# A change to a kernel

A Trainium2 kernel in Tile. Each change is traced through the code before it is run; then its result is given, and at the end why.

## The inputs

From the reference program:

~~~python
D_MODEL = 1024
BATCH = 1
SEQ = 512
DEPTH = 1
CHUNK = 64
N_PREV_CHUNKS = 8
BAND_CHUNKS = N_PREV_CHUNKS + 1
N_HEADS = 16
HEAD_DIM = 64
D_ATTN = N_HEADS * HEAD_DIM
D_CONV = D_MODEL
CONV_WIDTH = 3
MAX_REL = 256
D_FF = 4 * D_MODEL
N_BRANCHES = 2
EPS = 1e-6
NEG_INF = -1e30
DEPTH_2 = 2
F32 = jnp.float32
N_MIXERS = 4
GRID_W = 64
MEM_LEN = 256
NORM_EPS = 1e-6
ATT_HEADS = 16
ATT_KV_HEADS = 4
ATT_HEAD_DIM = D_MODEL // ATT_HEADS
ATT_Q_W = ATT_HEADS * ATT_HEAD_DIM
ATT_KV_W = ATT_KV_HEADS * ATT_HEAD_DIM
ROPE_THETA = 10000.0
WINDOW = 128
ATT_BLOCK = 128
NA_ROWS_MAX = 8
NA_COLS = 16
NA_QCOLS = 16
NA_KCOLS = NA_QCOLS + NA_COLS
X_HEADS = 4
X_HEAD_DIM = 128
X_W = X_HEADS * X_HEAD_DIM
HG_KEY_DIM = 128
HG_HEADS = D_MODEL // HG_KEY_DIM
HG_VAL_DIM = D_MODEL // HG_HEADS
HG_W = HG_HEADS * HG_KEY_DIM
HG_CHUNK = 16
SSM_INNER = 2 * D_MODEL
SSM_HEAD_DIM = 64
SSM_HEADS = SSM_INNER // SSM_HEAD_DIM
SSM_GROUPS = 8
SSM_HEADS_PER_GROUP = SSM_HEADS // SSM_GROUPS
def setup_inputs(seed=0):
    out = dict(first_inputs(seed))
    for name, value in second_inputs(seed + 1).items():
        if name != "x":
            out[name + "_2"] = value
    return out
def setup_inputs(seed=0):
    import zlib
    import numpy as np
    out = dict(_drawn_inputs(seed))
    spreads = {}
    factors = {'q_norm_g': 8.0,
     'k_norm_g': 8.0,
     'conv_b': 4.901,
     'b_gate': 8.0,
     'mem_norm_g_2': 4.602,
     'a_sink_2': 8.0,
     'b_lb_logits_2': 60.632,
     'ffn_conv_b_2': 4.283,
     'b_norm_g_2': 8.0}
    for name, (base, spread) in spreads.items():
        noise = np.random.default_rng([zlib.crc32(name.encode()), seed]).standard_normal(out[name].shape)
        drawn = base * np.exp(spread * noise) if base else spread * noise
        out[name] = jnp.asarray(drawn.astype(out[name].dtype))
    for name, factor in factors.items():
        out[name] = (out[name] * factor).astype(out[name].dtype)
    return out
~~~

## The kernel

This version passes the check below. Parts that the changes do not touch are left out, as marked.

~~~python
import math
from contextlib import ExitStack
import numpy as np
import concourse.bacc as bacc
import concourse.bass as bass
import concourse.tile as tile
from concourse import mybir
F32 = mybir.dt.float32
F32R = mybir.dt.float32r
I32 = mybir.dt.int32
U32 = mybir.dt.uint32
AF = mybir.ActivationFunctionType
ALU = mybir.AluOpType
PSUM = bass.MemoryType.PSUM
# ... lines 15 to 23 stand in the diff
RSQRT_MAGIC = 1597463007.0
DFF1 = 4096
DFF2 = 2816
NF2 = DFF2 // P
_COLS = {}
def _col(name, n):
    first = max((b for _, b in _COLS.values()), default=0)
# ... lines 31 to 44 left out
class Kernel:
    def __init__(self, ctx, tc, dram, dbg=None, stages=3):
        self.tc = tc
        self.nc = tc.nc
        self.dram = dram
# ... lines 50 to 58 left out
        self.sp = pool("small", 6)
        self.pa = pool("acc", 4, space=PSUM)
        self.pq = pool("part", 4, space=PSUM)
    def nm(self, s):
        self.n += 1
        return f"{s}_{self.n}"
    def c(self, name, shape=(P, T), dt=F32):
# ... lines 66 to 82 stand in the diff
    def col(self, name, i=0, n=1):
        a, _ = _COLS[name]
        return self.cols[:, a + i : a + i + n]
    def dbg(self, name, tiles):
        if self.dbg_to is None or name not in self.dbg_to:
            return
        for i, t in enumerate(tiles):
# ... lines 90 to 102 stand in the diff
        lo = make(name + "l", (P, T), F32R)
        self.split_into(hi, lo, src, scale)
        return hi, lo
    def split_into(self, hi, lo, src, scale=None):
        nc = self.nc
        if scale is None:
# ... lines 109 to 113 left out
    def weights(self, src, n):
        nc = self.nc
        raw = self.wp.tile([P, 1024], F32, name=self.nm("wr"), tag="wr", bufs=3)
        hi = self.wp.tile([P, 1024], F32R, name=self.nm("wh"), tag="wh", bufs=2)
        lo = self.wp.tile([P, 1024], F32R, name=self.nm("wl"), tag="wl", bufs=2)
        nc.sync.dma_start(raw[:, :n], src)
        nc.scalar.copy(hi[:, :n], raw[:, :n])
        nc.vector.tensor_tensor(lo[:, :n], raw[:, :n], hi[:, :n].bitcast(F32), op=ALU.subtract)
        return hi, lo
    def mm3(self, out, wh, wl, xh, xl, first, last):
        nc = self.nc
        nc.tensor.matmul(out, wh, xh, start=first, stop=False)
        nc.tensor.matmul(out, wh, xl, start=False, stop=False)
        nc.tensor.matmul(out, wl, xh, start=False, stop=last)
    def proj_fm(self, w, oc, xs, evac, width=T):
        out = self.acc()[:, :width]
        nk = len(xs)
        groups = [8] * (nk // 8) + ([nk % 8] if nk % 8 else [])
        if nk == 12:
            groups = [6, 6]
        k = 0
        for g in groups:
            wh, wl = self.weights(w[oc, :, k : k + g, :].rearrange("p k c -> p (k c)"), g * P)
            for i in range(g):
                s = slice(i * P, i * P + P)
                self.mm3(out, wh[:, s], wl[:, s], xs[k][0], xs[k][1], k == 0, k == nk - 1)
                k += 1
        return evac(out)
    def proj_tm(self, w, g, xs, evac, ntok=4):
        outs = [self.acc() for _ in range(ntok)]
        for kk in range(4):
            wh, wl = self.weights(w[g, kk], 1024)
            for i in range(2):
                k = 2 * kk + i
                ws = slice(i * 512, i * 512 + 512)
                for t in range(ntok):
                    s = slice(t * P, t * P + P)
                    xh, xl = xs[k]
                    nc = self.nc
                    nc.tensor.matmul(outs[t], xh[:, s], wh[:, ws], start=k == 0, stop=False)
                    nc.tensor.matmul(outs[t], xl[:, s], wh[:, ws], start=False, stop=False)
                    nc.tensor.matmul(outs[t], xh[:, s], wl[:, ws], start=False, stop=k == KC - 1)
        for t in range(ntok):
            evac(t, outs[t])
# ... lines 158 to 161 left out
        for _ in range(3):
# ... lines 163 to 166 left out
    def sq_add(self, acc, src, width=T):
        nc = self.nc
        if acc is None:
            acc = self.c("sqs", (P, width))
            nc.scalar.activation(acc, src, AF.Square)
            return acc
        sq = self.e("sq", width)
        nc.scalar.activation(sq, src, AF.Square)
        nc.gpsimd.tensor_tensor(acc, acc, sq, op=ALU.add)
        return acc
# ... lines 177 to 183 stand in the diff
        nc.vector.tensor_scalar(v, cps[:, :nt], 1.0 / dim, EPS, op0=ALU.mult, op1=ALU.add)
        r = self.sp.tile([P, nt], F32, name=self.nm("rstd"), tag=f"rstd{nt}", bufs=4)
        self.rsqrt(r, v)
        if not row:
            return r, None
# ... lines 189 to 195 stand in the diff
        return r, rb
    def run(self):
# ... lines 198 to 202 left out
        self.gq = self.kp.tile([P, 1], F32, name="gq")
        nc.vector.tensor_scalar_mul(self.gq, self.col("q_g"), 0.125)
        h = self.block1()
        if self.stages >= 2:
            h = self.layer(h, 0)
        if self.stages >= 3:
# ... lines 209 to 214 stand in the diff
        hs = []
        acc = None
        for i in range(KC):
            t = self.e("x")
            nc.sync.dma_start(t, dram["x"][i])
# ... lines 220 to 228 stand in the diff
            tg = self.gate1(8 + i, hs, rowb)
            def evac(ps, tg=tg):
                o = self.c("mp")
# ... lines 232 to 247 stand in the diff
            t = self.c("xr")
            nc.sync.dma_start(t, dram["x"][i])
            def evac(ps, t=t, i=i):
                nc.vector.tensor_tensor(t, ps, t, op=ALU.add)
                return self.split(t, self.col("norm2_g", i), "g")
# ... lines 253 to 260 stand in the diff
            for j in range(8):
                def evac(ps):
                    t = self.e("u")
# ... lines 264 to 270 stand in the diff
                    nc.vector.tensor_tensor(res[i], ps, res[i], op=ALU.add)
                self.proj_fm(dram["w_down"][part], i, us, evac)
        self.dbg("b1", res)
        return res
# ... lines 275 to 281 stand in the diff
            return t
        return self.proj_fm(self.dram["w_gate"], j, hs, evac)
    def conv1(self, i, hs, rowb):
# ... lines 285 to 294 left out
        wc = lambda j: self.col("conv_w", 8 * j + i)
        nc.vector.tensor_scalar(y, cg, wc(2), self.col("conv_b", i), op0=ALU.mult, op1=ALU.add)
        nc.vector.scalar_tensor_tensor(y[:, 1:], cg[:, : T - 1], wc(1), y[:, 1:], op0=ALU.mult, op1=ALU.add)
        nc.vector.scalar_tensor_tensor(y[:, 2:], cg[:, : T - 2], wc(0), y[:, 2:], op0=ALU.mult, op1=ALU.add)
# ... lines 299 to 400 stand in the diff
        for i in range(KC):
            t = self.e("mem", 256)
            nc.sync.dma_start(t, dram["mem"][i])
            hl = self.c("mm", (P, 2, 256), F32R)
            self.split_into(hl[:, 0, :], hl[:, 1, :], t, self.col("mem_g", i))
            mem.append((hl[:, 0, :], hl[:, 1, :]))
            acc = self.sq_add(acc, t, 256)
        return mem, self.stats(acc, D, 256)
    def memory_kv(self, layer):
        nc, dram = self.nc, self.dram
        mem, (rcol, rowb) = self.memory()
        ks, vs = [], []
        for j in range(4):
            if j % 2 == 0:
                t2 = self.c("mk", (P, 2, 256))
            k = t2[:, j % 2, :]
            self.proj_fm(dram["w_mem_k"][layer], j, mem, lambda ps: nc.vector.tensor_tensor(k, ps, rowb, op=ALU.mult), 256)
# ... lines 418 to 459 stand in the diff
        nc, dram = self.nc, self.dram
        g = lambda n, i: self.col("norm_g", (4 * layer + n) * 8 + i)
        if layer == 0:
            self.kv = self.memory_kv(0)
        kv = self.kv
        us, acc = [], None
        for i in range(KC):
            us.append(self.split(h[i], g(0, i), "u"))
            acc = self.sq_add(acc, h[i])
# ... lines 469 to 487 stand in the diff
            vs.append(self.split(h[i], g(2, i), "v"))
            acc = self.sq_add(acc, h[i])
        if layer == 0:
            self.kv = self.memory_kv(1)
        _, rowb = self.stats(acc, D)
        ys = None
        for p, (j0, j1) in enumerate(((0, 8), (8, 15), (15, 22))):
            hid = [self.ffn_chunk(layer, j, vs, rowb) for j in range(j0, j1)]
# ... lines 496 to 513 left out
    def adds(self, ys, i):
        nc = self.nc
        def evac(ps):
            if ys is not None:
                nc.vector.tensor_tensor(ys[i], ps, ys[i], op=ALU.add)
                return ys[i]
            t = self.c("yo")
            nc.scalar.copy(t, ps)
            return t
        return evac
    def post(self, w, xs, h, gcol, part=None):
        nc = self.nc
        ys, acc = [], None
        for i in range(KC):
            ys.append(self.proj_fm(w, i, xs, self.adds(part, i)))
            acc = self.sq_add(acc, ys[i])
        _, rowb = self.stats(acc, D)
# ... lines 531 to 534 left out
    def ffn_chunk(self, layer, j, vs, rowb):
# ... lines 536 to 544 left out
        nc.scalar.activation(y, z, AF.Identity, scale=wc(1), bias=self.col("ffn_b", layer * NF2 + j))
# ... lines 546 to 549 left out
        nc.vector.tensor_scalar(s, s, 0.044715, 1.0, op0=ALU.mult, op1=ALU.add)
        nc.gpsimd.tensor_tensor(s, s, y, op=ALU.mult)
        nc.scalar.activation(s, s, AF.Tanh, scale=math.sqrt(2.0 / math.pi))
        nc.vector.scalar_tensor_tensor(y, s, 1.0, y, op0=ALU.add, op1=ALU.mult)
        def gated(ps):
# ... lines 555 to 586 stand in the diff
        cos = self.const("cos")[:, 64 * t : 64 * t + 64].unsqueeze(1)
        sin = self.const("sin")[:, 64 * t : 64 * t + 64].unsqueeze(1)
        a = self.e("ra").rearrange("p (h d) -> p h d", d=64)[:, :nh, :]
        b = self.e("rb").rearrange("p (h d) -> p h d", d=64)[:, :nh, :]
        nc.vector.tensor_tensor(a, sv, cos.to_broadcast([P, nh, 64]), op=ALU.mult)
        nc.gpsimd.tensor_tensor(b[:, :, 0:32], sv[:, :, 32:64], sin[:, :, 0:32].to_broadcast([P, nh, 32]), op=ALU.mult)
        nc.gpsimd.tensor_tensor(b[:, :, 32:64], sv[:, :, 0:32], sin[:, :, 32:64].to_broadcast([P, nh, 32]), op=ALU.mult)
        return a, b
    def pair2(self, pair, c, q, kT, kvt):
        nc = self.nc
        kh, kl = kT
        qh, ql = self.transposed(q, c * P, 0.125, "qT")
        j = pair // 2
        win = self.const("win")
        spans = [(max(i - 1, 0), min(i + 2, 4)) for i in range(4)]
        width = [(b - a) * P for a, b in spans]
        pts = []
        for a in range(2):
            head = 2 * pair + a
            r = slice(64 * a, 64 * a + 64)
            mx = self.small("mx", 4)
            s = self.scores(width)
            for i in range(4):
                k0, k1 = spans[i][0] * P, spans[i][1] * P
                w0 = k0 - (i - 1) * P
                qs = slice(i * P, i * P + P)
                ps = self.ps("S", "s")
# ... lines 614 to 617 left out
            sink = self.col("sink", head)
            nc.vector.tensor_scalar(mx, mx, sink, -1.0, op0=ALU.max, op1=ALU.mult)
            self.softmax(s, mx, sink)
            pts.append(self.transposed_probs(s, spans))
        out = self.ps("O", "o")
        for n, kb in enumerate((1, 0, 2, 3)):
            i0, i1 = max(kb - 1, 0) * P, min(kb + 2, 4) * P
            for a in range(2):
                vc = 256 + 64 * j
# ... lines 627 to 639 stand in the diff
            nc.vector.tensor_tensor(p0[:, s], lg(d, 0), tm[:, s], op=ALU.subtract)
            nc.vector.tensor_tensor(p1[:, s], lg(d, 1), tm[:, s], op=ALU.subtract)
        nc.scalar.activation(p0, p0, AF.Exp)
        nc.scalar.activation(p1, p1, AF.Exp)
        nc.vector.tensor_tensor(tm, p0, p1, op=ALU.add)
        nc.vector.reciprocal(tm, tm)
        nc.vector.tensor_tensor(p0, p0, tm, op=ALU.mult)
        nc.vector.tensor_tensor(p1, p1, tm, op=ALU.mult)
        nc.vector.tensor_tensor(lb, p0, p1, op=ALU.add)
# ... lines 649 to 667 stand in the diff
        nc.scalar.activation(s, s, AF.Exp, scale=-1.0)
        nc.scalar.activation(s, s, AF.Ln, bias=1.0)
        nc.scalar.activation(s, s, AF.Exp, scale=-1.0)
        nc.gpsimd.tensor_tensor(z, z, s, op=ALU.mult)
# ... lines 672 to 678 stand in the diff
        nc.scalar.activation(e, z, AF.Exp, scale=-1.0)
# ... lines 680 to 686 stand in the diff
        nc.gpsimd.tensor_tensor(z, z, l1, op=ALU.add)
        nc.scalar.activation(z, z, AF.Exp, scale=-1.0)
        nc.gpsimd.tensor_scalar_mul(z, z, self.oml[:, c : c + 1])
        fl = lambda a: a.rearrange("p n j -> p (n j)")
        nc.vector.tensor_tensor_scan(fl(lf), fl(self.reset), fl(lf), 0.0, op0=ALU.mult, op1=ALU.add)
        return lf, z
    def gla_head(self, hd, us, rowb, vt, v0):
        nc, dram = self.nc, self.dram
        w = dram["b_w_fm"]
        q = self.proj_fm(w, hd, us, lambda ps: self.silu(ps, rowb))
        bf, kf = self.proj_fm(w, 8 + hd, us, lambda ps: self.forget(ps, rowb, hd))
        bb, kb = self.proj_fm(w, 16 + hd, us, lambda ps: self.forget(ps, rowb, 8 + hd))
        blk = lambda a: a.rearrange("p (n j) -> p n j", j=32)
        r4 = lambda a: a.rearrange("p (n j) -> p n j", n=4)
# ... lines 701 to 707 stand in the diff
                nc.vector.tensor_tensor(blk(t), a, b, op=ALU.subtract)
# ... lines 709 to 717 stand in the diff
        up, dn = mids(B, bf[:, :, 16:17], "bm")
        mul = lambda eng, o, a, b: eng.tensor_tensor(o, a, b, op=ALU.mult)
        mul(nc.vector, up, up, q)
        mul(nc.gpsimd, dn, dn, kf)
        psf = self.ps("gF", "s")
# ... lines 723 to 729 stand in the diff
        cu, cd = mids(C, bb[:, :, 16:17], "cm")
        mul(nc.vector, cd, cd, q)
        mul(nc.gpsimd, cu, cu, kb)
        psb = self.ps("gB", "s")
        for j in range(4):
# ... lines 735 to 743 stand in the diff
        nc.vector.tensor_copy(dcol, psd[:, :4])
        for j in range(4):
            s = slice(j * P, j * P + P)
            nc.vector.scalar_tensor_tensor(sd[:, s], self.const("ident"), dcol[:, j : j + 1], sd[:, s], op0=ALU.mult, op1=ALU.add)
# ... lines 748 to 751 left out
        tf = self.small("tf", 16, tag="tot")
        tb = self.small("tb", 16, tag="tot")
        nc.scalar.activation(tf, bf[:, :, 32:33].rearrange("p n j -> p (n j)"), AF.Exp)
        nc.scalar.activation(tb, bb[:, :, 32:33].rearrange("p n j -> p (n j)"), AF.Exp)
        for lev in range(4):
# ... lines 757 to 763 stand in the diff
            mul(nc.gpsimd, v(kd)[:, :, 1, :], v(kb)[:, :, 1, :], v(e_b)[:, :, 1, :])
            if lev < 2:
                ps = self.ps("gL", "s")
                for j in range(4):
                    s = slice(j * P, j * P + P)
                    nc.tensor.matmul(ps[:, s], kd[:, s], qd[:, s], start=True, stop=True)
                take(("m64", "m128")[lev], ps)
            elif lev == 2:
                ps = self.ps("gL", "s")
                for j in range(4):
# ... lines 774 to 780 stand in the diff
                for e in range(2):
                    ps = self.ps("gL", "s")
                    for jj in range(2):
# ... lines 784 to 790 stand in the diff
                tot = lambda a: a.rearrange("p (n e) -> p n e", e=2)
                bc = lambda a, e: tot(a)[:, :, e : e + 1].to_broadcast([P, n, half])
# ... lines 793 to 802 left out
        for j in range(4):
            vs = vt[j][:, v0 : v0 + P]
# ... lines 805 to 807 left out
            nc.tensor.matmul(out[:, (1 - e) * 256 : (1 - e) * 256 + 256], vs, s512[e][:, jj * 256 : jj * 256 + 256],
                             start=j == 0, stop=False, skip_group_check=True)
            nc.tensor.matmul(out[:, t : t + P], vs, s256[:, s], start=False, stop=False, skip_group_check=True)
            nc.tensor.matmul(out[:, s], vs, sd[:, s], start=False, stop=j == 3, skip_group_check=True)
        o = self.e("go")
# ... lines 813 to 819 stand in the diff
        nc.scalar.activation(lr, lr, AF.Ln)
        nc.scalar.activation(lr, lr, AF.Exp, scale=-0.5)
        mul(nc.vector, o, o, lr)
        gate = self.proj_fm(w, 24 + hd, us, lambda ps: self.silu(ps, rowb))
        mul(nc.gpsimd, o, o, gate)
        return self.split(o, self.col("b_norm_g", hd), "og")
def _fm(w):
    K, N = w.shape
    return w.reshape(K // P, P, N // P, P).transpose(2, 1, 0, 3)
# ... lines 829 to 834 stand in the diff
    c = np.zeros((P, NCONST), np.float32)
# ... lines 836 to 838 left out
    put("ident", np.eye(P, dtype=np.float32))
# ... lines 840 to 851 left out
    put("mb", (p // 32 == t // 32) & (t < p))
    return c
def _host(i):
    f = lambda n: np.asarray(i[n], np.float32) if np.asarray(i[n]).dtype != np.float32 else np.asarray(i[n])
    a = {}
# ... lines 857 to 863 stand in the diff
    a["w_attn_proj"] = _fm(f("w_attn_proj"))
# ... lines 865 to 867 left out
    a["w_down"] = np.stack([_fm(wd[1024 * j : 1024 * j + 1024]) for j in range(4)])
    wm = f("w_mem_kv_2")
# ... lines 870 to 876 stand in the diff
    a["b_w_tm"] = _tm(wb[:, 1024:2048])
    a["b_w_fm"] = _fm(np.concatenate([wb[:, :1024], wb[:, 2048:5120]], 1))
    a["b_w_xq"] = _fm(wb[:, 5120:])
    a["b_w_out"] = _fm(f("b_w_out_2")[0])
    a["ffn_w_in"] = np.stack([_fm(w) for w in f("ffn_w_in_2")])
# ... lines 882 to 894 left out
    put("k_g", np.tile(f("k_norm_g"), 2)[:, None])
# ... lines 896 to 905 left out
def build(arrays, dbg=None, stages=3):
    nc = bacc.Bacc("TRN2", target_bir_lowering=False, num_devices=1)
    dram = {n: nc.dram_tensor("in_" + n, v.shape, F32, kind="ExternalInput").ap() for n, v in arrays.items()}
# ... lines 909 to 920 left out
~~~

## The check

Each version is built for the chip and then run in the instruction-level simulator with its race detector on. The run must end, and the outputs must be finite and agree with the reference within bounds. A version can fail by a data race, a semaphore race, a deadlock, NaN or inf, wrong values, a read of memory that it has not written, or a refusal by the build. The simulator fills memory that was never written with NaN and refuses most reads of bytes that still belong to an earlier tile. Tile gives a tile its slot at its first write; tiles of one tag take their slots in the order in which the code first writes them, while other ready work may be reordered; a deadlock over slots is found when the kernel is built.

## Change 1, to the kernel above

~~~diff
--- before.py
+++ after.py
@@ -15,9 +15,9 @@
 P = 128
 T = 512
 D = 1024
-NC = 55
-NE = 10
-NW = 13
+NC = 44
+NE = 9
+NW = 14
 KC = 8
 EPS = 1e-6
 NEG = -1e30
@@ -66,17 +66,14 @@
         return self.cp.tile(list(shape), dt, name=self.nm(name), tag="c")
     def e(self, name, width=T):
         return self.ep.tile([P, width], F32, name=self.nm(name), tag="e")
-    def w(self, name, shape=(P, T), dt=F32, tag="w", bufs=None):
-        if tag == "w":
-            bufs = NW
-        return self.xp.tile(list(shape), dt, name=self.nm(name), tag=tag, bufs=bufs)
+    def w(self, name, tag, shape=(P, T), dt=F32):
+        return self.xp.tile(list(shape), dt, name=self.nm(name), tag=tag, bufs=self.bufs[tag])
     def small(self, name, n, dt=F32, tag="s"):
         return self.sp.tile([P, n], dt, name=self.nm(name), tag=f"{tag}{n}")
     def acc(self, name="acc"):
         return self.pa.tile([P, T], F32, name=self.nm(name), tag="acc")
     def ps(self, name, tag="s"):
-        bufs = {"s": 2, "t": 1, "o": 1}[tag]
-        return self.pq.tile([P, T], F32, name=self.nm(name), tag="p" + tag, bufs=bufs)
+        return self.pq.tile([P, T], F32, name=self.nm(name), tag="p" + tag, bufs={"s": 3, "o": 1}[tag])
     def const(self, name):
         a, b = _CO[name]
         return self.consts[:, a:b]
@@ -90,13 +87,16 @@
             shape = list(t.shape)
             d = self.nc.dram_tensor(f"dbg_{name}_{i}", shape, F32, kind="ExternalOutput").ap()
             self.nc.sync.dma_start(d, t.bitcast(F32) if t.dtype == F32R else t)
-    def phase(self, name):
+    def phase(self, name, **bufs):
         if self.xctx is not None:
             self.xctx.close()
         self.xctx = self.xp = None
         if name is not None:
+            self.bufs = bufs
             self.xctx = ExitStack()
             self.xp = self.xctx.enter_context(self.tc.tile_pool(name=name, bufs=1))
+    def hid(self, name, shape, dt):
+        return self.w(name, "hid", shape, dt)
     def split(self, src, scale=None, name="x", make=None):
         make = make or self.c
         hi = make(name + "h", (P, T), F32R)
@@ -177,7 +177,7 @@
     def stats(self, sqsum, dim, width=T, row=True):
         nc = self.nc
         nt = width // P
-        cps = self.ps("st", "t")
+        cps = self.ps("st")
         for t in range(nt):
             nc.tensor.matmul(cps[:, t : t + 1], sqsum[:, t * P : t * P + P], self.const("ones")[:, 0:1], start=True, stop=True)
         v = self.small("v", nt)
@@ -189,7 +189,7 @@
         dg = self.e("diag", width)
         for t in range(nt):
             nc.vector.tensor_scalar_mul(dg[:, t * P : t * P + P], self.const("ident"), r[:, t : t + 1])
-        rps = self.ps("rps", "t")
+        rps = self.ps("rps")
         nc.tensor.matmul(rps[:, :width], self.const("ones"), dg, start=True, stop=True)
         rb = self.c("rowb", (P, width))
         nc.scalar.copy(rb, rps[:, :width])
@@ -209,6 +209,7 @@
             h = self.layer(h, 1)
         for i in range(KC):
             nc.sync.dma_start(self.dram["out"][i], h[i])
+        self.phase(None)
     def block1(self):
         nc, dram = self.nc, self.dram
         x = []
@@ -220,9 +221,6 @@
             hs.append(self.split(t, self.col("norm1_g", i), "h"))
             acc = self.sq_add(acc, t)
         rcol, rowb = self.stats(acc, D)
-        self.phase("attn1")
-        yattn = [None] * 8
-        self.attention1(0, hs, rcol, yattn)
         ycv = [self.conv1(i, hs, rowb) for i in range(KC)]
         part = []
         for i in range(KC):
@@ -232,16 +230,16 @@
                 nc.vector.scalar_tensor_tensor(o, tg, 1.0, ps, op0=ALU.add, op1=ALU.mult)
                 return o
             part.append(self.proj_fm(dram["w_conv_proj"], i, ycv, evac))
-        self.attention1(1, hs, rcol, yattn)
-        ga = [self.gate1(i, hs, rowb) for i in range(KC)]
-        merged = []
-        for i in range(KC):
-            def evac(ps, i=i):
+        self.phase("attn", tok=2, T=8, bias=2, sc=4, pt=3)
+        yattn = [self.unit1(i, hs, rcol) for i in range(8)]
+        for i in range(KC):
+            tg = self.gate1(i, hs, rowb)
+            def evac(ps, tg=tg):
                 o = self.e("mg")
-                nc.vector.scalar_tensor_tensor(o, ga[i], 1.0, ps, op0=ALU.add, op1=ALU.mult)
-                nc.gpsimd.tensor_tensor(o, o, part[i], op=ALU.add)
-                return self.split(o, 0.5, "m")
-            merged.append(self.proj_fm(dram["w_attn_proj"], i, yattn, evac))
+                nc.vector.scalar_tensor_tensor(o, tg, 1.0, ps, op0=ALU.add, op1=ALU.mult)
+                nc.gpsimd.tensor_tensor(part[i], o, part[i], op=ALU.add)
+            self.proj_fm(dram["w_attn_proj"], i, yattn, evac)
+        merged = [self.split(t, 0.5, "m") for t in part]
         acc = None
         res, h2 = [], []
         for i in range(KC):
@@ -253,8 +251,7 @@
             h2.append(self.proj_fm(dram["w_out"], i, merged, evac))
             res.append(t)
             acc = self.sq_add(acc, t)
-        self.dbg("xattn", res)
-        self.phase(None)
+        self.phase("up", hid=28)
         _, rowb = self.stats(acc, D)
         for part in range(4):
             us = []
@@ -264,7 +261,7 @@
                     nc.vector.scalar_tensor_tensor(t, ps, 0.0, rowb, op0=ALU.max, op1=ALU.mult)
                     s = self.e("us")
                     nc.scalar.activation(s, t, AF.Square)
-                    return self.split(s, None, "u")
+                    return self.split(s, None, "u", self.hid)
                 us.append(self.proj_fm(dram["w_up"], 8 * part + j, h2, evac))
             for i in range(KC):
                 def evac(ps, i=i):
@@ -275,7 +272,7 @@
     def gate1(self, j, hs, rowb):
         nc = self.nc
         def evac(ps):
-            t = self.c("gt")
+            t = self.e("gt")
             nc.vector.tensor_tensor(t, ps, rowb, op=ALU.mult)
             nc.vector.tensor_scalar(t, t, self.col("b_gate", j), 0.5, op0=ALU.add, op1=ALU.mult)
             nc.scalar.activation(t, t, AF.Tanh)
@@ -299,102 +296,108 @@
         bg = self.proj_fm(w, i, hs, scaled)
         nc.gpsimd.tensor_tensor(y, y, bg, op=ALU.mult)
         return self.split(y, None, "yc")
-    def tok_scaled(self, outs, rcol, name):
+    def tok_scaled(self, outs, rcol, name, tag=None):
         nc = self.nc
         def evac(t, ps):
-            o = self.c(name)
+            o = self.c(name) if tag is None else self.w(name, tag)
             nc.scalar.activation(o, ps, AF.Copy, scale=rcol[:, t : t + 1])
             outs.append(o)
         return evac
-    def attention1(self, g, hs, rcol, yattn):
-        nc, dram = self.nc, self.dram
-        q, k, v = [], [], []
-        self.proj_tm(dram["w_in_tm"], g, hs, self.tok_scaled(q, rcol, "q"))
-        self.proj_tm(dram["w_in_tm"], 2 + g, hs, self.tok_scaled(k, rcol, "k"))
-        self.proj_tm(dram["w_in_tm"], 4 + g, hs, self.tok_scaled(v, rcol, "v"))
-        ssq = self.sp.tile([P, 64], F32, name=self.nm("ssq"), tag="ssq", bufs=2)
-        for n, t in enumerate(q + k):
-            sq = self.e("qsq")
-            nc.gpsimd.tensor_tensor(sq, t, t, op=ALU.mult)
-            nc.vector.tensor_reduce(ssq[:, 8 * n : 8 * n + 8], sq.rearrange("p (h d) -> p h d", d=64), axis=mybir.AxisListType.X, op=ALU.add)
+    def proj_unit(self, w, g, xs, rcol):
+        nc = self.nc
+        outs = [self.acc() for _ in range(4)]
+        for kk in range(4):
+            wh, wl = self.weights(w[g, kk], 768)
+            for i in range(2):
+                k = 2 * kk + i
+                xh, xl = xs[k]
+                ws = slice(i * 384, i * 384 + 384)
+                for t in range(4):
+                    s = slice(t * P, t * P + P)
+                    o = outs[t][:, :384]
+                    nc.tensor.matmul(o, xh[:, s], wh[:, ws], start=k == 0, stop=False)
+                    nc.tensor.matmul(o, xl[:, s], wh[:, ws], start=False, stop=False)
+                    nc.tensor.matmul(o, xh[:, s], wl[:, ws], start=False, stop=k == KC - 1)
+        tok = self.w("tok", "tok", (P, 4, 384))
+        for t in range(4):
+            nc.scalar.activation(tok[:, t, :], outs[t][:, :384], AF.Copy, scale=rcol[:, t : t + 1])
+        return tok
+    def wt(self, name, shape, dt):
+        return self.w(name, "T", shape, dt)
+    def transposed(self, toks, scale, name):
+        nc = self.nc
+        ps = self.ps("tr")
+        for t in range(4):
+            nc.tensor.transpose(ps[:, t * P : t * P + P], toks[t], self.const("ident"))
+        return self.split(ps, scale, name, self.wt)
+    def unit1(self, pair, hs, rcol):
+        nc = self.nc
+        tok = self.proj_unit(self.dram["w_qkv"], pair, hs, rcol)
+        ssq = self.small("ssq", 16)
+        for t in range(4):
+            sq = self.e("qsq", 256)
+            nc.gpsimd.tensor_tensor(sq, tok[:, t, :256], tok[:, t, :256], op=ALU.mult)
+            nc.vector.tensor_reduce(ssq[:, 4 * t : 4 * t + 4], sq.rearrange("p (h d) -> p h d", d=64), axis=mybir.AxisListType.X, op=ALU.add)
         nc.vector.tensor_scalar(ssq, ssq, 1.0 / 64, EPS, op0=ALU.mult, op1=ALU.add)
-        rs = self.sp.tile([P, 64], F32, name=self.nm("qkr"), tag="qkr", bufs=2)
+        rs = self.small("qkr", 16)
         self.rsqrt(rs, ssq)
-        for n, t in enumerate(q + k):
-            tv = t.rearrange("p (h d) -> p h d", d=64)
-            nc.vector.tensor_tensor(tv, tv, rs[:, 8 * n : 8 * n + 8].unsqueeze(2).to_broadcast([P, 8, 64]), op=ALU.mult)
-        for c in range(4):
-            yattn[4 * g + c] = self.pair1(4 * g + c, c, q, k, v)
-    def transposed(self, toks, c0, scale, name, make=None):
-        nc = self.nc
-        ps = self.ps("tr", "t")
         for t in range(4):
-            nc.tensor.transpose(ps[:, t * P : t * P + P], toks[t][:, c0 : c0 + P], self.const("ident"))
-        return self.split(ps, scale, name, make or self.wt)
-    def wt(self, name, shape, dt):
-        return self.w(name, shape, dt, "T", 6)
-    def pair1(self, pair, c, q, k, v):
-        nc = self.nc
-        qh, ql = self.transposed(q, c * P, self.gq, "qT")
-        kh, kl = self.transposed(k, c * P, self.col("k_g"), "kT")
-        width = [P, 2 * P, 3 * P, 4 * P]
+            tv = tok[:, t, :256].rearrange("p (h d) -> p h d", d=64)
+            nc.vector.tensor_tensor(tv, tv, rs[:, 4 * t : 4 * t + 4].unsqueeze(2).to_broadcast([P, 4, 64]), op=ALU.mult)
+        qT = self.transposed([tok[:, t, 0:P] for t in range(4)], self.gq, "qT")
+        kT = self.transposed([tok[:, t, P : 2 * P] for t in range(4)], self.col("k_g"), "kT")
         pts = []
         for a in range(2):
-            head = 2 * pair + a
-            r = slice(64 * a, 64 * a + 64)
-            bias = self.w("bias", tag="bias", bufs=2)
-            nc.sync.dma_start(bias, self.dram["rel"][head])
+            bias = self.w("bias", "bias")
+            nc.sync.dma_start(bias, self.dram["rel"][2 * pair + a])
             nc.gpsimd.memset(bias[0:64, 448:512], NEG)
-            s = self.scores(width)
-            mx = self.small("mx", 4)
+            pt = self.w("pt", "pt", (P, 13 * P))
             for i in range(4):
-                n = width[i]
-                qs = slice(i * P, i * P + P)
-                ps = self.ps("S", "s")
-                self.mm3(ps[:, :n], qh[r, qs], ql[r, qs], kh[r, :n], kl[r, :n], True, True)
-                nc.vector.tensor_tensor_reduce(
-                    out=s[i], in0=ps[:, :n], in1=bias[:, 512 - n :], scale=1.0, scalar=NEG,
-                    op0=ALU.add, op1=ALU.max, accum_out=mx[:, i : i + 1])
-            nc.vector.tensor_scalar_mul(mx, mx, -1.0)
-            self.softmax(s, mx)
-            pts.append(self.transposed_probs(s, [(0, i + 1) for i in range(4)]))
+                n = P * (i + 1)
+                self.probs(qT, kT, a, i, 0, n, bias[:, 512 - n :], None, pt, i * P, 3 * P)
+            pts.append(pt)
         out = self.ps("O", "o")
         for kb in range(4):
             for a in range(2):
-                vc = c * P + 64 * a
-                nc.tensor.matmul(out[64 * a : 64 * a + 64, kb * P :], v[kb][:, vc : vc + 64], pts[a][kb],
-                                 start=kb == 0, stop=kb == 3)
+                nc.tensor.matmul(out[64 * a : 64 * a + 64, kb * P :], tok[:, kb, 256 + 64 * a : 320 + 64 * a],
+                                 pts[a][:, 4 * kb * P : (3 * kb + 4) * P], start=kb == 0, stop=kb == 3)
         return self.split(out, None, "ya")
-    def scores(self, width):
-        s = self.w("sc", (P, 1280), tag="sc", bufs=4)
-        o = np.cumsum([0] + width)
-        return [s[:, o[i] : o[i + 1]] for i in range(4)]
-    def softmax(self, s, mx, sink=None):
-        nc = self.nc
-        den = self.small("den", 4)
-        for i in range(4):
-            nc.scalar.activation(s[i], s[i], AF.Exp, bias=mx[:, i : i + 1], accum_out=den[:, i : i + 1])
+    def probs(self, qT, kT, a, i, k0, k1, bias, sink, pt, first, step):
+        nc = self.nc
+        n = k1 - k0
+        r = slice(64 * a, 64 * a + 64)
+        qs = slice(i * P, i * P + P)
+        ps = self.ps("S")[:, :n]
+        self.mm3(ps, qT[0][r, qs], qT[1][r, qs], kT[0][r, k0:k1], kT[1][r, k0:k1], True, True)
+        s = self.w("sc", "sc")[:, :n]
+        mx = self.small("mx", 1)
+        nc.vector.tensor_tensor_reduce(out=s, in0=ps, in1=bias, scale=1.0, scalar=NEG, op0=ALU.add, op1=ALU.max, accum_out=mx)
+        if sink is None:
+            nc.vector.tensor_scalar_mul(mx, mx, -1.0)
+        else:
+            nc.vector.tensor_scalar(mx, mx, sink, -1.0, op0=ALU.max, op1=ALU.mult)
+        den = self.small("den", 1)
+        nc.scalar.activation(s, s, AF.Exp, bias=mx, accum_out=den)
         if sink is not None:
-            sk = self.small("sk", 4)
+            sk = self.small("sk", 1)
             nc.scalar.activation(sk, mx, AF.Exp, bias=sink)
             nc.vector.tensor_tensor(den, den, sk, op=ALU.add)
         nc.vector.reciprocal(den, den)
-        for i in range(4):
-            nc.gpsimd.tensor_scalar_mul(s[i], s[i], den[:, i : i + 1])
-    def transposed_probs(self, s, spans):
-        nc = self.nc
-        see = [[i for i in range(4) if spans[i][0] <= kb < spans[i][1]] for kb in range(4)]
-        pt = self.scores([len(x) * P for x in see])
-        for kb in range(4):
-            ps = self.ps("PT", "t")
-            for n, i in enumerate(see[kb]):
-                o = (kb - spans[i][0]) * P
-                nc.tensor.transpose(ps[:, n * P : n * P + P], s[i][:, o : o + P], self.const("ident"))
-            if kb % 2 == 0:
-                nc.scalar.copy(pt[kb], ps[:, : len(see[kb]) * P])
-            else:
-                nc.vector.tensor_copy(pt[kb], ps[:, : len(see[kb]) * P])
-        return pt
+        nc.vector.tensor_scalar_mul(s, s, den)
+        pT = self.ps("PT")
+        for m in range(n // P):
+            nc.tensor.transpose(pT[:, m * P : m * P + P], s[:, m * P : m * P + P], self.const("ident"))
+        nb = n // P
+        src = pT[:, :n].rearrange("p (m q) -> p m q", q=P)
+        if nb > 1:
+            dst = pt[:, first : first + (nb - 1) * (step + 0) + P]
+            dst = bass.AP(tensor=pt.tensor, offset=pt.offset + first, ap=[list(pt.ap[0]), [step, nb], [1, P]])
+        else:
+            dst = pt[:, first : first + P].unsqueeze(1)
+        if i in (0, 3):
+            nc.scalar.copy(dst, src)
+        else:
+            nc.vector.tensor_copy(dst, src)
     def memory(self):
         nc, dram = self.nc, self.dram
         mem, acc = [], None
@@ -418,42 +421,33 @@
             ks.append(k)
         self.proj_tm(dram["w_mem_v"], layer, mem, self.tok_scaled(vs, rcol, "mv"), 2)
         return ks, vs
-    def xproj(self, w, us, rowb):
-        nc = self.nc
-        xq = []
-        def evac(ps):
-            t = self.w("xq", tag="T", bufs=6)
-            nc.vector.tensor_tensor(t, ps, rowb, op=ALU.mult)
-            return t
-        for j in range(4):
-            xq.append(self.proj_fm(w, j, us, evac))
-        return xq
-    def cross(self, xq, mem_kv):
+    def cross(self, w, us, rowb, mem_kv, tag):
         nc = self.nc
         ks, vs = mem_kv
         sc = 128 ** -0.5
         outs = []
         for hd in range(4):
-            mx = self.small("mx", 4)
-            den = self.small("den", 4)
-            s = self.scores([256] * 4)
+            xq = self.w("xq", tag)
+            self.proj_fm(w, hd, us, lambda ps: nc.vector.tensor_tensor(xq, ps, rowb, op=ALU.mult))
+            pt = [self.w("xp", tag) for _ in range(2)]
             for i in range(4):
-                ps = self.ps("xS", "s")
-                nc.tensor.matmul(ps[:, :256], xq[hd][:, i * P : i * P + P], ks[hd], start=True, stop=True)
-                nc.vector.tensor_reduce(mx[:, i : i + 1], ps[:, :256], axis=mybir.AxisListType.X, op=ALU.max)
-                nc.vector.tensor_scalar_mul(mx[:, i : i + 1], mx[:, i : i + 1], -sc)
-                nc.scalar.activation(s[i], ps[:, :256], AF.Exp, scale=sc, bias=mx[:, i : i + 1], accum_out=den[:, i : i + 1])
-            nc.vector.reciprocal(den, den)
-            for i in range(4):
-                nc.gpsimd.tensor_scalar_mul(s[i], s[i], den[:, i : i + 1])
+                mx, den = self.small("mx", 1), self.small("den", 1)
+                ps = self.ps("xS")[:, :256]
+                nc.tensor.matmul(ps, xq[:, i * P : i * P + P], ks[hd], start=True, stop=True)
+                nc.vector.tensor_reduce(mx, ps, axis=mybir.AxisListType.X, op=ALU.max)
+                nc.vector.tensor_scalar_mul(mx, mx, -sc)
+                s = self.e("xs", 256)
+                nc.scalar.activation(s, ps, AF.Exp, scale=sc, bias=mx, accum_out=den)
+                nc.vector.reciprocal(den, den)
+                nc.vector.tensor_scalar_mul(s, s, den)
+                pT = self.ps("xT")
+                for m in range(2):
+                    nc.tensor.transpose(pT[:, m * P : m * P + P], s[:, m * P : m * P + P], self.const("ident"))
+                for m in range(2):
+                    nc.scalar.copy(pt[m][:, i * P : i * P + P], pT[:, m * P : m * P + P])
             out = self.ps("xO", "o")
-            for mb in range(2):
-                ps = self.ps("xT", "t")
-                for i in range(4):
-                    nc.tensor.transpose(ps[:, i * P : i * P + P], s[i][:, mb * P : mb * P + P], self.const("ident"))
-                t = self.e("xpt")
-                nc.scalar.copy(t, ps)
-                nc.tensor.matmul(out, vs[mb][:, hd * P : hd * P + P], t, start=mb == 0, stop=mb == 1)
+            for m in range(2):
+                nc.tensor.matmul(out, vs[m][:, hd * P : hd * P + P], pt[m], start=m == 0, stop=m == 1)
             outs.append(self.split(out, None, "xo"))
         return outs
     def layer(self, h, layer):
@@ -469,19 +463,17 @@
         r = self.stats(acc, D)
         spill = self.spill(h, layer)
         if layer == 0:
-            self.phase("window")
+            self.phase("window", xq=5, tok=2, T=6, sc=4, pt=3)
             cat = self.window(us, r, kv)
             w_out = dram["a_w_out"]
         else:
-            self.phase("gla")
-            cat = self.hgrn(us, r)
-            self.phase("cross")
-            cat += self.cross(self.xproj(dram["b_w_xq"], us, r[1]), kv)
+            self.phase("gla", const=1, pad=4, f=6, w=NW, vt=4)
+            cat = self.hgrn(us, r, kv)
             w_out = dram["b_w_out"]
         h = self.reload(spill)
         self.dbg(f"cat{layer}", [c[0] for c in cat])
         h = self.post(w_out, cat, h, lambda i: g(1, i))
-        self.phase(None)
+        self.phase("ffn", hid=28)
         self.dbg(f"mix{layer}", h)
         vs, acc = [], None
         for i in range(KC):
@@ -555,32 +547,51 @@
             u = self.e("up")
             nc.vector.tensor_tensor(u, ps, rowb, op=ALU.mult)
             nc.gpsimd.tensor_tensor(u, u, y, op=ALU.mult)
-            return self.split(u, 0.5, "hid")
+            return self.split(u, 0.5, "hid", self.hid)
         return self.proj_fm(w, NF2 + j, vs, gated)
     def window(self, us, r, kv):
         nc, dram = self.nc, self.dram
         rcol, rowb = r
-        kvt = []
-        self.proj_tm(dram["a_w_tm"], 2, us, self.tok_scaled(kvt, rcol, "kv"))
-        cross = self.cross(self.xproj(dram["a_w_xq"], us, rowb), kv)
+        cross = self.cross(dram["a_w_xq"], us, rowb, kv, "xq")
         outs = []
-        for g in range(2):
-            q, kt = [], []
-            self.proj_tm(dram["a_w_tm"], g, us, self.tok_scaled(q, rcol, "q"))
-            for t in range(4):
-                d = self.e("kd")[:, :256]
-                dv = d.rearrange("p (h e d) -> p h e d", e=2, d=64)
-                tmp = self.rope_tok(kvt[t][:, 128 * g : 128 * g + 128], 2, t)
-                for e in range(2):
-                    nc.vector.tensor_tensor(dv[:, :, e, :], tmp[0], tmp[1], op=ALU.add)
-                kt.append(d)
-            kT = [self.transposed(kt, j * P, None, "kT", self.c) for j in range(2)]
-            for t in range(4):
-                tmp = self.rope_tok(q[t], 8, t)
-                nc.vector.tensor_tensor(q[t].rearrange("p (h d) -> p h d", d=64), tmp[0], tmp[1], op=ALU.add)
-            for c in range(4):
-                outs.append(self.pair2(4 * g + c, c, q, kT[c // 2], kvt))
+        for g in range(4):
+            outs += self.unit2(g, us, rcol)
         return outs + cross
+    def unit2(self, g, us, rcol):
+        nc = self.nc
+        tok = self.proj_unit(self.dram["a_w_qkv"], g, us, rcol)
+        kd = []
+        for t in range(4):
+            a, b = self.rope_tok(tok[:, t, :320], 5, t)
+            tv = tok[:, t, :256].rearrange("p (h d) -> p h d", d=64)
+            nc.vector.tensor_tensor(tv, a[:, :4], b[:, :4], op=ALU.add)
+            d = self.e("kd", 128)
+            for e in range(2):
+                nc.vector.tensor_tensor(d[:, 64 * e : 64 * e + 64], a[:, 4], b[:, 4], op=ALU.add)
+            kd.append(d)
+        kT = self.transposed(kd, None, "kT")
+        win = self.const("win")
+        outs = []
+        for c in range(2):
+            qT = self.transposed([tok[:, t, c * P : c * P + P] for t in range(4)], 0.125, "qT")
+            pts = []
+            for a in range(2):
+                pt = self.w("pt", "pt", (P, 4 * 384))
+                for i in range(4):
+                    b0, b1 = max(i - 1, 0), min(i + 2, 4)
+                    w0 = (b0 - i + 1) * P
+                    self.probs(qT, kT, a, i, b0 * P, b1 * P, win[:, w0 : w0 + (b1 - b0) * P], self.col("sink", 4 * g + 2 * c + a),
+                               pt, b0 * 384 + (i - b0 + 1) * P, 256)
+                pts.append(pt)
+            out = self.ps("O", "o")
+            for n, kb in enumerate((1, 0, 2, 3)):
+                i0, i1 = max(kb - 1, 0), min(kb + 2, 4)
+                o = kb * 384 + (i0 - kb + 1) * P
+                for a in range(2):
+                    nc.tensor.matmul(out[64 * a : 64 * a + 64, i0 * P : i1 * P], tok[:, kb, 320:384], pts[a][:, o : o + (i1 - i0) * P],
+                                     start=n == 0, stop=n == 3, skip_group_check=True)
+            outs.append(self.split(out, None, "ya"))
+        return outs
     def rope_tok(self, src, nh, t):
         nc = self.nc
         sv = src.rearrange("p (h d) -> p h d", d=64)
@@ -627,13 +638,12 @@
                 nc.tensor.matmul(out[64 * a : 64 * a + 64, i0:i1], kvt[kb][:, vc : vc + 64], pts[a][kb],
                                  start=n == 0, stop=n == 3, skip_group_check=True)
         return self.split(out, None, "ya")
-    def hgrn(self, us, r):
+    def hgrn(self, us, r, kv):
         nc, dram = self.nc, self.dram
         rcol, rowb = r
         lg = lambda d, l: self.col("lb", (2 * d + l) * 8, 8)
         p0, p1, tm = self.small("p0", 16, tag="lb"), self.small("p1", 16, tag="lb"), self.small("tm", 16, tag="lb")
-        lb = self.w("lb", (P, 16), tag="lb")
-        oml = self.w("oml", (P, 16), tag="oml")
+        lb, oml = self.small("lbs", 16, tag="lb"), self.small("oml", 16, tag="lb")
         for d in range(2):
             s = slice(8 * d, 8 * d + 8)
             nc.vector.tensor_tensor(tm[:, s], lg(d, 0), lg(d, 1), op=ALU.max)
@@ -649,19 +659,20 @@
         nc.vector.tensor_tensor(lb, lb, p0, op=ALU.subtract)
         nc.vector.tensor_scalar(oml, lb, -1.0, 1.0, op0=ALU.mult, op1=ALU.add)
         self.lb, self.oml = lb, oml
-        self.reset = self.w("reset", (P, 16, 33), tag="reset")
+        self.reset = self.w("reset", "const", (P, 16, 33))
         nc.gpsimd.memset(self.reset, 1.0)
         nc.gpsimd.memset(self.reset[:, :, 0:1], 0.0)
+        cross = self.cross(dram["b_w_xq"], us, rowb, kv, "w")
         outs = []
         for hd in range(8):
             if hd % 4 == 0:
                 vt = []
-                self.proj_tm(dram["b_w_tm"], hd // 4, us, self.tok_scaled(vt, rcol, "v"))
+                self.proj_tm(dram["b_w_tm"], hd // 4, us, self.tok_scaled(vt, rcol, "v", "vt"))
             outs.append(self.gla_head(hd, us, rowb, vt, (hd % 4) * P))
-        return outs
+        return outs + cross
     def silu(self, ps, rowb):
         nc = self.nc
-        z = self.c("sz")
+        z = self.w("sz", "f")
         nc.vector.tensor_tensor(z, ps, rowb, op=ALU.mult)
         s = self.e("ss")
         nc.gpsimd.tensor_scalar_max(s, z, -44.0)
@@ -672,7 +683,7 @@
         return z
     def forget(self, ps, rowb, c):
         nc = self.nc
-        z = self.c("fz")
+        z = self.w("fz", "f")
         nc.vector.tensor_tensor(z, ps, rowb, op=ALU.mult)
         nc.gpsimd.tensor_scalar_max(z, z, -44.0)
         e = self.e("fe")
@@ -680,7 +691,7 @@
         l1 = self.e("l1")
         nc.scalar.activation(l1, e, AF.Ln, bias=1.0)
         nc.scalar.activation(e, e, AF.Ln, scale=self.lb[:, c : c + 1], bias=1.0)
-        lf = self.w("lf", (P, 16, 33), tag="pad", bufs=4)
+        lf = self.w("lf", "pad", (P, 16, 33))
         nc.gpsimd.memset(lf[:, :, 0:1], 0.0)
         b = lambda a: a.rearrange("p (n j) -> p n j", j=32)
         nc.vector.tensor_tensor(lf[:, :, 1:], b(e), b(l1), op=ALU.subtract)
@@ -701,7 +712,7 @@
         full = [P, 16, 32]
         B, C = bf[:, :, 1:33], bb[:, :, 0:32]
         def decay(a, b, name):
-            t = self.w(name)
+            t = self.w(name, "w")
             if b is None:
                 nc.scalar.activation(blk(t), a, AF.Exp)
             else:
@@ -709,9 +720,9 @@
                 nc.scalar.activation(t, t, AF.Exp)
             return t
         def mids(x, m, name):
-            d = self.w(name)
+            d = self.w(name, "w")
             nc.vector.tensor_tensor(blk(d), x, m.to_broadcast(full), op=ALU.subtract)
-            up = self.w(name + "u")
+            up = self.w(name + "u", "w")
             nc.scalar.activation(up, d, AF.Exp)
             nc.scalar.activation(d, d, AF.Exp, scale=-1.0)
             return up, d
@@ -723,7 +734,7 @@
         for j in range(4):
             s = slice(j * P, j * P + P)
             nc.tensor.matmul(psf[:, s], dn[:, s], up[:, s], start=True, stop=True)
-        sd = self.w("sd")
+        sd = self.w("sd", "w")
         nc.scalar.copy(sd, psf)
         def take(mask, ps):
             nc.vector.copy_predicated(r4(sd), self.const(mask).bitcast(U32).unsqueeze(1).to_broadcast([P, 4, P]), r4(ps))
@@ -735,9 +746,9 @@
             s = slice(j * P, j * P + P)
             nc.tensor.matmul(psb[:, s], cu[:, s], cd[:, s], start=True, stop=True)
         take("mb", psb)
-        dg = self.w("dg")
+        dg = self.w("dg", "w")
         mul(nc.gpsimd, dg, q, kb)
-        psd = self.ps("gD", "t")
+        psd = self.ps("gD")
         for j in range(4):
             nc.tensor.matmul(psd[:, j : j + 1], dg[:, j * P : j * P + P], self.const("ones")[:, 0:1], start=True, stop=True)
         dcol = self.small("dcol", 4)
@@ -757,7 +768,7 @@
             half = 32 << lev
             n = T // (2 * half)
             v = lambda a: a.rearrange("p (n e j) -> p n e j", e=2, j=half)
-            qd, kd = self.w("qd"), self.w("kd")
+            qd, kd = self.w("qd", "w"), self.w("kd", "w")
             mul(nc.vector, v(qd)[:, :, 1, :], v(q)[:, :, 1, :], v(i_f)[:, :, 1, :])
             mul(nc.gpsimd, v(qd)[:, :, 0, :], v(q)[:, :, 0, :], v(i_b)[:, :, 0, :])
             mul(nc.vector, v(kd)[:, :, 0, :], v(kf)[:, :, 0, :], v(e_f)[:, :, 0, :])
@@ -774,7 +785,7 @@
                     s = slice(j * P, j * P + P)
                     t = (j ^ 1) * P
                     nc.tensor.matmul(ps[:, s], kd[:, s], qd[:, t : t + P], start=True, stop=True)
-                s256 = self.w("s256")
+                s256 = self.w("s256", "w")
                 nc.scalar.copy(s256, ps)
             else:
                 s512 = []
@@ -784,7 +795,7 @@
                         j = 2 * e + jj
                         nc.tensor.matmul(ps[:, jj * 256 : jj * 256 + 256], kd[:, j * P : j * P + P],
                                          qd[:, (1 - e) * 256 : (1 - e) * 256 + 256], start=True, stop=True)
-                    t = self.w("s512")
+                    t = self.w("s512", "w")
                     nc.scalar.copy(t, ps)
                     s512.append(t)
             if lev < 3:
@@ -813,7 +824,7 @@
         nc.scalar.copy(o, out)
         sq = self.e("gsq")
         nc.scalar.activation(sq, out, AF.Square)
-        psn = self.ps("gN", "t")
+        psn = self.ps("gN")
         nc.tensor.matmul(psn, self.const("ones"), sq, start=True, stop=True)
         lr = self.e("glr")
         nc.vector.tensor_scalar(lr, psn, 1.0 / P, EPS, op0=ALU.mult, op1=ALU.add)
@@ -829,6 +840,10 @@
 def _tm(w):
     K, N = w.shape
     return w.reshape(4, 2, P, N // 512, 512).transpose(3, 0, 2, 1, 4).reshape(N // 512, 4, P, 1024)
+def _units(parts):
+    w = np.concatenate(parts, 2)
+    n = w.shape[1]
+    return w.reshape(4, 2, P, n, 384).transpose(3, 0, 2, 1, 4).reshape(n, 4, P, 768)
 def _fcol(v):
     return v.reshape(-1, P).T
 def _constants():
@@ -857,7 +872,7 @@
     a["x"] = f("x")[0].T.reshape(KC, P, T)
     a["mem"] = f("mem_2")[0].T.reshape(KC, P, 256)
     w_in = f("w_in")
-    a["w_in_tm"] = _tm(w_in[:, :3072])
+    a["w_qkv"] = _units([w_in[:, 1024 * j : 1024 * j + 1024].reshape(D, 8, P) for j in range(3)])
     a["w_in_fm"] = _fm(w_in[:, 3072:])
     a["w_gate"] = _fm(f("w_gate"))
     a["w_conv_proj"] = _fm(f("w_conv_proj"))
@@ -870,7 +885,7 @@
     a["w_mem_k"] = np.stack([_fm(wm[l, :, :512]) for l in range(2)])
     a["w_mem_v"] = np.concatenate([_tm(wm[l, :, 512:]) for l in range(2)])
     wa = f("a_w_in_2")[0]
-    a["a_w_tm"] = _tm(wa[:, :1536])
+    a["a_w_qkv"] = _units([wa[:, :1024].reshape(D, 4, 256), wa[:, 1024:1280].reshape(D, 4, 64), wa[:, 1280:1536].reshape(D, 4, 64)])
     a["a_w_xq"] = _fm(wa[:, 1536:])
     a["a_w_out"] = _fm(f("a_w_out_2")[0])
     wb = f("b_w_in_2")[0]
~~~

### Trace

1. Hunks in order.
   - Constants: NC 55→44, NE 10→9, NW 13→14.
   - `w` takes a mandatory tag and reads `self.bufs[tag]`. `ps` becomes "s": 3, "o": 1. `phase` takes slot counts. `hid` is new.
   - `stats`: both PSUM tiles move to "ps". `run` closes the last phase.
   - `block1`: convolution first, then eight `unit1` calls. `part[i]` is accumulated in place and `merged` is split at the end. The up phase puts `us` in "hid".
   - `gate1`: result moves from "c" to "e".
   - `proj_unit`, `unit1`, `probs`, `unit2` replace `attention1`, `pair1`, `scores`, `softmax`. `probs` builds a `bass.AP` by hand.
   - `cross`: per-block softmax, query projection inside. `hgrn`: cross comes first, `vt` in tag "vt", `lb` and `oml` in small tag "lb16", `silu` and `forget` results in "f".
   - Host: `_units`, `w_qkv`, `a_w_qkv`.

2. PSUM. "acc" has 4 banks, "ps" 3, "po" 1: eight banks of 2 KiB. `proj_unit` takes four acc tiles with 384 fp32 columns, 1536 bytes, each inside one bank. A `probs` trip uses S then PT, and S is read by `tensor_tensor_reduce` before PT is needed. Three slots suffice.

3. SBUF, in bytes per partition, phase pool plus c, e and weights.
   - Before: c 55·2048 = 112640, e 20480, weights (3+2+2)·4096 = 28672, sum 161792. The gla phase added 13·2048 + 4·2112 + 2112 + 2·64 = 37312, giving 199104.
   - After: c 90112, e 18432, weights 28672, sum 137216.
   - attn: 2·6144 + 8·2048 + 2·2048 + 4·2048 + 3·6656 = 60928.
   - window: 5·2048 + 12288 + 6·2048 + 8192 + 3·6144 = 61440, giving 198656.
   - up and ffn: 57344. gla: 2112 + 8448 + 12288 + 28672 + 8192 = 59712.
   - The new peak is 448 bytes under the old one. Small tags s1 and s16 appear, about 576 bytes with padding, while `ssq` and `qkr` at 64 columns, two slots each, 1024 bytes, disappear. The total does not grow.

4. Can 44 "c" slots deadlock?
   - Convolution stage: hs 16, rowb 1, ycv 16, part 8 = 41, with the gate now in "e".
   - Attention: hs 16, rowb 1, part 8, yattn 16 = 41. `merged` needs 16 more, but hs and yattn end before it.
   - Output projection: merged 16, xr 8, g 16, sqs 1 = 41.
   - Window: us 16, cross 8, ya 16 = 40. `rowb` and `kv` end after cross.
   - hgrn: us 16, rowb 1, cross 8, og 16 = 41, since `vt`, `sz` and `fz` left the tag.
   - `post`: cat 24, h 8, ys 8, sqs 1 = 41.
   - `memory_kv(1)`: h 8, vs 16, sqs 1, mem 8, its sums 2, mk 2, mv 2 = 39.
   
   All fit under 44. Temporaries of `conv1` at lines 285 to 294 are not shown, nor are lines 531 to 534.

5. Other tags.
   - "T" in attn: 4 per unit, 8 slots. Window: kT pair plus one qT pair live, 6 slots.
   - "pt": 2 live of 3. "sc": 1 live of 4. "tok": 1 of 2.
   - "f": q, kf, kb, gate, 4 of 6. "pad": 2 of 4. "vt": 4 of 4; the second load waits for head 3, whose matmuls do not depend on it.
   - "lb16": p0, p1, tm, lbs, oml = 5 of 6.
   - "hid": 16 live in up, 16 at most in ffn, of 28.
   - "e" in `unit2`: four kd plus a and b, 6 of 9.

6. Does each phase name every tag it meets? attn: tok, T, bias, sc, pt, all given. window: xq, tok, T, sc, pt, all given; `cross` is called with "xq". gla: const, pad, f, w, vt; `cross` uses "w". `split` calls `make(name + "h", (P, T), F32R)`, which matches `hid` and `wt`. `pair2` still names removed helpers, but nothing printed calls it.

7. Host layout. The q, k, v parts are (1024, 8, 128) each, joined to (1024, 8, 384). `reshape(4, 2, P, n, 384).transpose(3, 0, 2, 1, 4)` gives n, kk, p, i, column. `proj_unit` reads `ws = i * 384` with k = 2·kk + i, row (2kk+i)·128 + p. It agrees. The windowed units hold 256 q, 64 k, 64 v columns of kv head g. Heads 4g..4g+3 belong to kv head g, as `j = pair // 2` had it.

8. `unit1` probabilities. Block m of row block i lands at i·128 + m·384.
   - i=0: 0. i=1: 128, 512. i=2: 256, 640, 1024. i=3: 384, 768, 1152, 1536.
   - Reads `4 * kb * P : (3 * kb + 4) * P`: kb=0: 0..512; kb=1: 512..896, the blocks at 512, 640, 768; kb=2: 1024..1280; kb=3: 1536..1664.
   
   Every read block is written, and the end 1664 equals 13·128. The gaps at 896 and 1280 to 1536 are never read.

9. `unit2` probabilities, step 256. i=0: first 128, blocks 128, 384. i=1: 256, 512, 768. i=2: 640, 896, 1152. i=3: 1024, 1280. Reads: kb=0: 128..384; kb=1: 384..768; kb=2: 768..1152; kb=3: 1152..1408. All covered. The mask offset for i=0 is 128, the same as the old `w0 = k0 - (i - 1) * P`.

10. Accumulation in the "O" bank. Kb=1 starts and writes columns 0..384; kb=2 then reaches 128..512. Columns 384..512 have clear bits from the start over the whole bank, so they overwrite. The Trainium skill's PSUM page states that `first_mm` clears a bank over the written quadrants. The a=0 and a=1 halves lie in different quadrants, so neither clears the other. In `unit1`, kb=0 covers all 512 columns.

11. The hand-built operand: `ap=[list(pt.ap[0]), [step, nb], [1, P]]` with `offset=pt.offset + first`. Does a later dimension leave the row? The SBUF page warns of that; largest element 384 + 3·384 + 127 = 1663 < 1664. Partition step comes from dim 0 alone. The tensor is `pt.tensor`, so accesses should attach to the tile. Whether the tile object exposes these fields is not printed; tiles already accept `.rearrange`, `.bitcast` and `.dtype`, as an access pattern does. For nb=1 both sides are [P, 1, P].

12. In-place edits. `tv` is overwritten only after `a` and `b` are computed from `tok`. In `unit1` columns 0..256 are scaled and v at 256..384 is untouched. `ssq` has 4·4 columns, all written before the rescale. `part[i]` is read by the split after its addition. GpSimd touches only SBUF, such as `o`, `part`, `sq` and `tok`. The new copies out of PSUM run on ScalarE or VectorE.

13. `cross`. The lambda runs inside `proj_fm`, so it binds the current `xq`. Each `pt[m]` gets four 128-column copies, all 512 columns, before the matmul. The exponent uses scale and bias -sc·max as before.

14. Softmax in `probs`. `mx` is negated before Exp, and with a sink the max is taken first; `sk` is added to `den`. One column per block computes what the four-column form did.

15. Weighing. No fault was found in space, slot order, coverage or indices. The riskiest new access is the strided `bass.AP` write into `pt`, closed by the reads `4 * kb * P : (3 * kb + 4) * P` matching it block for block. What remains is how the builder treats that object, and the unprinted temporaries against fewer slots. The forecast is a pass.

Verdict before the run: it passes the check (chance of passing: 79 in 100).

### Result

The version passed the check.

## Why change 1 passed

A near version deadlocked:

~~~text
DeadlockException: Deadlock detected!
Tile gt_899_4403 (needed by I-4404, InstTensorTensor from kernel.py::277) is waiting for a slot of tag 'c' of pool 'chunks' (bufs=44); all of that tag's slots are held by gt_884_4298, gt_889_4333, gt_894_4368, hh_10_101, hh_14_110, hh_18_119, hh_22_128, hh_26_137, hh_2_84, hh_30_146, hh_6_92, hl_11_102, hl_15_111, hl_19_120, hl_23_129, hl_27_138, hl_31_147, hl_3_85, hl_7_93, mp_193_1122, mp_203_1190, mp_213_1258, mp_223_1326, mp_233_1394, mp_243_1462, mp_253_1530, mp_263_1598, rowb_39_182, yah_339_1932, yah_416_2265, yah_493_2598, yah_570_2931, yah_647_3264, yah_724_3597, yah_801_3930, yah_878 [cut]
[cut]
~~~

From that version to this one:

~~~diff
--- before.py
+++ after.py
@@ -233,13 +233,12 @@
         self.phase("attn", tok=2, T=8, bias=2, sc=4, pt=3)
         yattn = [self.unit1(i, hs, rcol) for i in range(8)]
-        ga = [self.gate1(i, hs, rowb, self.c) for i in range(KC)]
-        merged = []
-        for i in range(KC):
-            def evac(ps, i=i):
+        for i in range(KC):
+            tg = self.gate1(i, hs, rowb)
+            def evac(ps, tg=tg):
                 o = self.e("mg")
-                nc.vector.scalar_tensor_tensor(o, ga[i], 1.0, ps, op0=ALU.add, op1=ALU.mult)
-                nc.gpsimd.tensor_tensor(o, o, part[i], op=ALU.add)
-                return self.split(o, 0.5, "m")
-            merged.append(self.proj_fm(dram["w_attn_proj"], i, yattn, evac))
+                nc.vector.scalar_tensor_tensor(o, tg, 1.0, ps, op0=ALU.add, op1=ALU.mult)
+                nc.gpsimd.tensor_tensor(part[i], o, part[i], op=ALU.add)
+            self.proj_fm(dram["w_attn_proj"], i, yattn, evac)
+        merged = [self.split(t, 0.5, "m") for t in part]
         acc = None
         res, h2 = [], []
@@ -271,8 +270,8 @@
         self.dbg("b1", res)
         return res
-    def gate1(self, j, hs, rowb, make=None):
+    def gate1(self, j, hs, rowb):
         nc = self.nc
         def evac(ps):
-            t = (make or self.e)("gt")
+            t = self.e("gt")
             nc.vector.tensor_tensor(t, ps, rowb, op=ALU.mult)
             nc.vector.tensor_scalar(t, t, self.col("b_gate", j), 0.5, op0=ALU.add, op1=ALU.mult)
~~~

The place where the two versions differ is the "c" tag between attention and `w_attn_proj`, one of several stages that step 4 counts at 41. There `hs` holds 16 slots, `rowb` 1, `part` 8 and `yattn` 16: 41 of the 44 given by `NC = 44`.

In the near version, `ga = [self.gate1(i, hs, rowb, self.c) for i in range(KC)]` wrote all eight gates to "c" before any projection. Three fit. The message shows that: the holders include gt_884, gt_889 and gt_894, all sixteen hh and hl tiles, eight mp, `rowb_39` and eight yah (the list is cut, and the eight low halves are likely behind the cut). The fourth gate, gt_899, waits. No slot can be freed, because later gates still read `hs` and `rowb`, and the projections that read `yattn`, `part` and the gates come after all eight in the order of the tag "acc", whose four slots the waiting gates hold.

This version writes each gate with `t = self.e("gt")` and consumes it in the same trip, so "c" stays at 41. `nc.gpsimd.tensor_tensor(part[i], o, part[i], op=ALU.add)` keeps the sum in the slot of `part[i]`. In the order of the code, `merged = [self.split(t, 0.5, "m") for t in part]` asks for its 16 slots only after the last reads of `hs` and `yattn`. The deciding rule is a slot taken at first write, as the check's text says, and freed after the last access.

The trace in hindsight. The forecast was right. Step 4 decided it: its 41 tiles (16 + 1 + 8 + 16), with the gate in "e" and `merged` after `hs` and `yattn` end, are the count that separates the two versions.

Recounted and agreeing: the gla peak before, 199104, the window peak now, 198656, and both `pt` layouts in steps 8 and 9.

Step 15 ranked the strided `bass.AP` write as the riskiest access; the near run shows the slot margin was the tighter place.

Step 4 left the `conv1` temporaries and one stretch of `post` open as unprinted, and step 11 left the fields of the tile object open. The pass settles both for the build and the simulator only; a chip was not run.

To carry over. When a tag's slot count is cut, count the tiles live at each stage, including any list built in full before its first consumer. If the count plus that list exceeds the slots, check whether every holder still has a later reader.
